# A change to a kernel

A Trainium2 kernel in Tile. Each change is traced through the code before it is run; then its result is given, and at the end why.

## The inputs

From the reference program:

~~~python
D_MODEL = 1024
BATCH = 1
SEQ = 512
DEPTH = 1
CHUNK = 64
MIX_WIDTH = D_MODEL
CONV_W = MIX_WIDTH // 2
LRU_W = MIX_WIDTH - CONV_W
N_CONV_HEADS = 8
N_LRU_HEADS = 8
CONV_HD = CONV_W // N_CONV_HEADS
LRU_HD = LRU_W // N_LRU_HEADS
SHORT_CONV_K = 3
LRU_CONV_K = 4
LRU_C = 8.0
N_IN = 3 * CONV_W + 2 * LRU_W
PEER_HEADS = 8
PEER_TOPK = 16
N_KEYS = 128
N_EXPERTS = N_KEYS * N_KEYS
PEER_DK = 128
PEER_DK_HALF = PEER_DK // 2
PEER_BLOCK = 128
EPS = 1e-6
kernel_name = "hybrid_conv_rglru_peer_adaln_block"
_drawn_inputs = setup_inputs
def setup_inputs(seed: int = 0) -> dict:
    key = jax.random.key(seed)
    ks = jax.random.split(key, 24)
    f32 = jnp.float32
    L = DEPTH
    def nrm(k, shape, scale):
        return jax.random.normal(k, shape, f32) * scale
    a8 = jax.random.uniform(ks[13], (L, N_LRU_HEADS, LRU_HD), f32, 0.9, 0.999)
    a_base = a8 ** (1.0 / LRU_C)
    lru_lambda = jnp.log(a_base) - jnp.log1p(-a_base)
    return {
        "x": nrm(ks[0], (BATCH, SEQ, D_MODEL), 1.0),
        "c": nrm(ks[1], (BATCH, D_MODEL), 1.0),
        "w_ada": nrm(ks[2], (L, D_MODEL, 6 * D_MODEL), 0.5 * D_MODEL ** -0.5),
        "b_ada": nrm(ks[3], (L, 6 * D_MODEL), 0.02),
        "norm1_g": 1.0 + nrm(ks[4], (L, D_MODEL), 0.02),
        "w_in": nrm(ks[5], (L, D_MODEL, N_IN), D_MODEL ** -0.5),
        "conv_a_w": nrm(ks[6], (L, SHORT_CONV_K, CONV_W), SHORT_CONV_K ** -0.5),
        "conv_b_w": nrm(ks[7], (L, LRU_CONV_K, LRU_W), LRU_CONV_K ** -0.5),
        "conv_b_b": nrm(ks[8], (L, LRU_W), 0.02),
        "w_r": nrm(ks[9], (L, N_LRU_HEADS, LRU_HD, LRU_HD), LRU_HD ** -0.5),
        "b_r": nrm(ks[10], (L, N_LRU_HEADS, LRU_HD), 0.02),
        "w_i": nrm(ks[11], (L, N_LRU_HEADS, LRU_HD, LRU_HD), LRU_HD ** -0.5),
        "b_i": nrm(ks[12], (L, N_LRU_HEADS, LRU_HD), 0.02),
        "lru_lambda": lru_lambda,
        "gn_a": 1.0 + nrm(ks[14], (L, CONV_W), 0.02),
        "gn_b": 1.0 + nrm(ks[15], (L, LRU_W), 0.02),
        "w_out": nrm(ks[16], (L, MIX_WIDTH, D_MODEL), MIX_WIDTH ** -0.5),
        "norm2_g": 1.0 + nrm(ks[17], (L, D_MODEL), 0.02),
        "w_q": nrm(ks[18], (L, D_MODEL, PEER_HEADS * PEER_DK), D_MODEL ** -0.5),
        "sub_keys": nrm(ks[19], (L, PEER_HEADS, 2, N_KEYS, PEER_DK_HALF), PEER_DK_HALF ** -0.5),
        "expert_u": nrm(ks[20], (L, N_EXPERTS, D_MODEL), D_MODEL ** -0.5),
        "expert_v": nrm(ks[21], (L, N_EXPERTS, D_MODEL), PEER_HEADS ** -0.5),
        "final_g": 1.0 + nrm(ks[22], (D_MODEL,), 0.02),
    }
def setup_inputs(seed=0):
    import zlib
    import numpy as np
    out = dict(_drawn_inputs(seed))
    spreads = {}
    factors = {'norm1_g': 5.495,
     'conv_b_b': 3.281,
     'b_r': 53.912,
     'b_i': 48.931,
     'gn_a': 22.112,
     'gn_b': 53.321,
     'norm2_g': 29.417,
     'final_g': 22.299}
    for name, (base, spread) in spreads.items():
        noise = np.random.default_rng([zlib.crc32(name.encode()), seed]).standard_normal(out[name].shape)
        drawn = base * np.exp(spread * noise) if base else spread * noise
        out[name] = __import__('jax').numpy.asarray(drawn.astype(out[name].dtype))
    for name, factor in factors.items():
        out[name] = (out[name] * factor).astype(out[name].dtype)
    return out
~~~

## The kernel

This version passes the check below. Parts that the changes do not touch are left out, as marked.

~~~python
from contextlib import ExitStack
from itertools import chain, cycle
import concourse.bass as bass
import concourse.tile as tile
from concourse import mybir
from concourse._compat import with_exitstack
F32 = mybir.dt.float32
FR = mybir.dt.float32r
F16 = mybir.dt.float16
I32 = mybir.dt.int32
U32 = mybir.dt.uint32
AF = mybir.ActivationFunctionType
OP = mybir.AluOpType
AX = mybir.AxisListType
T = 512
D = 1024
KB = 8
NT = 4
NE = 128
EPS = 1e-6
SMALL = {}
_off = 0
# ... lines 23 to 26 left out
NSMALL = _off
@with_exitstack
def block_kernel(ctx, tc, xT, small, w_ada1, w_ada, b_ada, w_in, w_r, w_i, w_out, w_q, keys, uT, u, v, final_g, out):
    nc = tc.nc
    PS = bass.MemoryType.PSUM
    const = ctx.enter_context(tc.tile_pool(name="const", bufs=1))
    persist = ctx.enter_context(tc.tile_pool(name="persist", bufs=1))
    wring = ctx.enter_context(tc.tile_pool(name="wring", bufs=2))
    dram = ctx.enter_context(tc.tile_pool(name="dram", bufs=1, space=bass.MemoryType.DRAM))
    def sm(name, lo=0, n=None):
        o, w = SMALL[name]
        return small_sb[:, o + lo:o + lo + (w if n is None else n)]
    small_sb = const.tile([128, NSMALL], F32, name="small_sb")
    nc.sync.dma_start(small_sb, small)
    boot = ExitStack()
    ii = boot.enter_context(tc.tile_pool(name="boot", bufs=1)).tile([128, 128], I32, name="ii")
    nc.gpsimd.iota(ii, pattern=[[1, 128]], base=0, channel_multiplier=-1)
    ident = const.tile([128, 128], F32, name="ident")
    nc.vector.tensor_scalar(ident, ii, 0.0, None, op0=OP.is_equal)
    boot.close()
    iota = const.tile([128, 128], F32, name="iota")
    nc.gpsimd.iota(iota, pattern=[[1, 128]], base=0, channel_multiplier=0, allow_small_or_imprecise_dtypes=True)
    const.tile([128, 24], F32, name="pad")
    ones = const.tile([128, 1], F32, name="ones")
    nc.vector.memset(ones, 1.0)
    sel2 = const.tile([128, XB], F32, name="sel2")
    nc.vector.tensor_add(sel2, ident[:, 0:XB], ident[:, XB:2 * XB])
    h2 = persist.tile([128, 2, KB, T], FR, name="h2")
    h2h, h2l = h2[:, 0], h2[:, 1]
    def load_w(src):
        raw = wring.tile([128, KB, 128], F32, name="wraw", bufs=WR)
        nc.sync.dma_start(raw, src)
        return raw
    def high(raw):
        hi = wring.tile([128, KB, 128], FR, name="whi", bufs=WB)
        nc.scalar.activation(hi, raw, AF.Copy)
        return hi
    def low(raw, hi):
        lo = wring.tile([128, KB, 128], FR, name="wlo", bufs=WB)
        nc.vector.tensor_sub(lo, raw, hi.bitcast(F32))
        return lo
    def split_w(raw):
        hi = high(raw)
        return hi, low(raw, hi)
    def mm3(ps, hi, lo, xh, xl, ks, first, last):
        for k in ks:
            nc.tensor.matmul(ps, hi[:, k, :], xh(k), start=first and k == ks[0], stop=False)
            nc.tensor.matmul(ps, hi[:, k, :], xl(k), start=False, stop=False)
            nc.tensor.matmul(ps, lo[:, k, :], xh(k), start=False, stop=last and k == ks[-1])
    pro = ExitStack()
    pers2 = pro.enter_context(tc.tile_pool(name="pers2", bufs=1))
    xs = pers2.tile([128, KB, T], F32, name="xs")
    for k in range(0, KB, 2):
        nc.sync.dma_start(xs[:, k:k + 2, :], xT[k * 128:(k + 2) * 128, :].rearrange("(k p) t -> p k t", p=128))
    keys_sb = pers2.tile([128, 8, 128], F32, name="keys_sb")
    psA = pro.enter_context(tc.tile_pool(name="psA", bufs=1, space=PS))
    psZ = pro.enter_context(tc.tile_pool(name="psZ", bufs=1, space=PS))
    sq_pool = pro.enter_context(tc.tile_pool(name="sq", bufs=2))
    adac = const.tile([128, 48], F32, name="adac")
    def rsqrt_small(dst, src, scale, n, seed=False):
        m = const.tile([128, 64], F32, name="rs_m")[:, :n]
        t = const.tile([128, 64], F32, name="rs_t")[:, :n]
# ... lines 89 to 103 left out
    ada_pool = adx.enter_context(tc.tile_pool(name="ada", bufs=2, side="right"))
    def ada_group(g):
        pr = psA.tile([128, T], F32, name="ps_row")
        nc.vector.memset(pr, 0.0)
        def piece(k, e, name="wada", bufs=3):
            wt = ada_pool.tile([128, 1024], F32, name=name, bufs=bufs)
            o = (g - 1) * 2048 + e * 1024
            nc.sync.dma_start(wt, w_ada[k * 128:(k + 1) * 128, o:o + 1024])
            return wt
        def row_mm(b, st, wt, first, last):
            nc.tensor.matmul(pr[32 * b:32 * b + 1, :], st, wt[:, (b % 2) * 512:(b % 2 + 1) * 512],
                             start=first, stop=last, skip_group_check=True)
# ... lines 116 to 131 left out
        row = ada_pool.tile([128, T], F32, name="row", bufs=2)
        nc.scalar.activation(row, pr, AF.Copy)
        pc = psA.tile([128, 4, 128], F32, name="ps_row")
# ... lines 135 to 141 left out
    cs = const.tile([128, KB], F32, name="cs")
    nc.scalar.activation(cs, sm("c"), AF.Silu)
    pst = psA.tile([128, NT], F32, name="ps_col")
    def stat(src, first, last):
        for t in range(NT):
            nc.tensor.matmul(pst[:, t:t + 1], src[:, t * 128:(t + 1) * 128], ones,
                             start=first and t == 0, stop=last and t == NT - 1, skip_group_check=True)
    sqs = []
    def sq_sum(k, split):
        if k == 0:
            sqs[:] = [pers2.tile([128, T], F32, name="sqa")]
# ... lines 153 to 155 left out
        sq = sq_pool.tile([128, T], F32, name="sq")
# ... lines 157 to 166 left out
    def rows_of(ps, rstd):
        for t in range(NT):
            nc.tensor.matmul(ps[:, t * 128:(t + 1) * 128], rstd[:, t:t + 1].to_broadcast([128, 128]), ident,
                             start=True, stop=True)
    for k in range(KB):
        sq_sum(k, False)
    rstd1 = const.tile([128, NT], F32, name="rstd1")
    rsqrt_small(rstd1, pst, 1.0 / D, NT)
    psr = psA.tile([128, T], F32, name="ps_rs")
    rows_of(psr, rstd1)
    a0 = ExitStack()
    ada0 = a0.enter_context(tc.tile_pool(name="ada0", bufs=12))
    xn1 = ada0.tile([128, KB, T], F32, name="xn1", bufs=1)
    def ada_quarter(j):
        pr = psZ.tile([128, 256], F32, name="ps_g", bufs=2)
        nc.vector.memset(pr, 0.0)
        for k2 in range(4):
            wt = ada0.tile([128, 2, 2, 256], F32, name="wada0")
            nc.sync.dma_start(wt.rearrange("p a b c -> p (a b c)"), w_ada1[4 * j + k2])
            for b in range(4):
                nc.tensor.matmul(pr[32 * b:32 * b + 1, :], cs[:, 2 * k2 + b // 2:2 * k2 + b // 2 + 1],
                                 wt[:, b // 2, b % 2, :], start=(k2 == 0), stop=(k2 == 3), skip_group_check=True)
        row = ada0.tile([128, 256], F32, name="row0", bufs=2)
        nc.scalar.activation(row, pr, AF.Copy)
        pc = psA.tile([128, 2, 128], F32, name="ps_row")
# ... lines 192 to 201 left out
    A1 = const.tile([128, KB], F32, name="A1")
    h1h, h1l = h2h, h2l
    def modulate(t1, k, A, B, hh, hl, full=None):
        f = sq_pool.tile([128, T], F32, name="mfull")
        nc.vector.tensor_scalar(f, t1, A[:, k:k + 1], B[:, k:k + 1], op0=OP.mult, op1=OP.add)
        nc.scalar.activation(hh[:, k, :], t1, AF.Identity, scale=A[:, k:k + 1], bias=B[:, k:k + 1])
        nc.vector.tensor_sub(hl[:, k, :], f, hh[:, k, :].bitcast(F32))
        if full is not None:
            full(k, f)
# ... lines 211 to 219 left out
    sp = const.tile([128, 4], F32, name="sp")
    l4 = const.tile([128, 8, 4], F32, name="l4")
# ... lines 222 to 244 left out
    g2d = dram.tile([2, 512], F32, name="g2d")
    mx = ExitStack()
    mixp = mx.enter_context(tc.tile_pool(name="mixp", bufs=1))
    ybuf_h = mixp.tile([128, KB, T], FR, name="ybuf_h")
    ybuf_l = mixp.tile([128, KB, T], FR, name="ybuf_l")
    bdh = mixp.tile([128, KB, 128], FR, name="bdh")
    bdl = mixp.tile([128, KB, 128], FR, name="bdl")
    hmean = pers2.tile([128, 128], FR, name="sqa")
# ... lines 253 to 256 left out
    def ada_rest():
        bdr = wring.tile([128, KB, 128], F32, name="wraw", bufs=WR)
        nc.vector.memset(bdr, 0.0)
        for s in range(2):
            for w, wsrc in enumerate((w_r, w_i)):
                nc.sync.dma_start(bdr[64 * s:64 * s + 64, 4 * w:4 * w + 4, 64 * s:64 * s + 64],
                                  wsrc[s::2].rearrange("h i j -> i h j"))
        nc.scalar.activation(bdh, bdr, AF.Copy)
        nc.vector.tensor_sub(bdl, bdr, bdh.bitcast(F32))
        yield
        yield from ada_group(1)
        grow = yield from ada_group(2)
        for b in range(2):
            nc.sync.dma_start(g2d[b:b + 1, :], grow[32 * (2 + b):32 * (2 + b) + 1, :])
        nc.sync.dma_start(keys_sb, keys)
        yield
    ada_it = ada_rest()
    mix = mx.enter_context(tc.tile_pool(name="mix", bufs=1))
    hx = lambda k: h1h[:, k, :]
    lx = lambda k: h1l[:, k, :]
    def zblock(n, name):
# ... lines 278 to 285 left out
        ps = psZ.tile([128, T], F32, name=name, bufs=3)
# ... lines 287 to 289 left out
    def head_norm(y, c, g):
        sq = sq_pool.tile([128, T], F32, name="sq")
        nc.scalar.activation(sq, y, AF.Square)
        sqh = sq_pool.tile([128, T], FR, name="mt1")
        nc.scalar.activation(sqh, sq, AF.Copy)
        sql = sq_pool.tile([128, T], FR, name="mt1")
        nc.vector.scalar_tensor_tensor(sql, sq, EPS, sqh.bitcast(F32), op0=OP.add, op1=OP.subtract)
        ph = psA.tile([128, T], F32, name="ps_rs")
        nc.tensor.matmul(ph, hmean, sqh, start=True, stop=False)
        nc.tensor.matmul(ph, hmean, sql, start=False, stop=True)
        r0 = sq_pool.tile([128, T], F32, name="mfull")
        nc.scalar.activation(r0, ph, AF.Abs_reciprocal_sqrt)
        pr = sq_pool.tile([128, T], F32, name="sq")
# ... lines 303 to 305 left out
        yn = sq_pool.tile([128, T], F32, name="mfull")
# ... lines 307 to 309 left out
    xpad = mix.tile([128, T + 3], F32, name="xpad")
    nc.vector.memset(xpad[:, 0:3], 0.0)
    vpad = mix.tile([128, T + 2], F32, name="vpad")
    nc.vector.memset(vpad[:, 0:2], 0.0)
    pend = []
    for cb in range(4):
# ... lines 316 to 318 left out
        mt = lambda n: mix.tile([128, T], F32, name=n)
# ... lines 320 to 325 left out
        pg = psZ.tile([128, T], F32, name="ps_g", bufs=2)
        pi = psZ.tile([128, T], F32, name="ps_g", bufs=2)
        xch = mix.tile([128, T], FR, name="cg")
        nc.scalar.activation(xch, xc, AF.Copy)
        xcl = mix.tile([128, T], FR, name="acc")
# ... lines 331 to 360 left out
        y = mix.tile([128, T], F32, name="y", bufs=2)
        pend.append((y, 4 + cb, sm("gnb", cb, 1)))
        nc.vector.scalar_tensor_tensor(y, x2, 0.5, h, op0=OP.mult, op1=OP.mult)
        pc = zblock(4 + cb, "ps_z")
        cg = mix.tile([128, T], F32, name="cg")
# ... lines 366 to 369 left out
        acc = mix.tile([128, T], F32, name="acc")
# ... lines 371 to 374 left out
        y = mix.tile([128, T], F32, name="y", bufs=2)
        nc.vector.tensor_mul(y, acc, pb)
        pend.append((y, cb, sm("gna", cb, 1)))
    head_norm(*pend.pop())
    pst = psA.tile([128, NT], F32, name="ps_col")
    kord = [4, 0, 5, 1, 6, 2, 7, 3]
    oraw = {0: load_w(w_out[0]), 1: load_w(w_out[1])}
    for m in range(KB):
# ... lines 383 to 385 left out
        ps = psZ.tile([128, T], F32, name="ps_z", bufs=3)
# ... lines 387 to 391 left out
    qp = pro.enter_context(tc.tile_pool(name="qp", bufs=2))
    x1d = dram.tile([T, D], F32, name="x1d")
    def x1_mm(i, bank=None):
        t, e = divmod(i, 2)
        pool, name, bufs = bank or (psZ, "ps_z", 3)
        pt = pool.tile([128, 4, 128], F32, name=name, bufs=bufs)
        for k in range(4):
            nc.tensor.transpose(pt[:, k, :], xs[:, 4 * e + k, t * 128:(t + 1) * 128], ident)
        return i, pt
    def x1_out(i, pt):
        t, e = divmod(i, 2)
        xn = qp.tile([128, T], F32, name="xn", bufs=4)
        nc.scalar.activation(xn, pt, AF.Copy)
        nc.gpsimd.dma_start(x1d[t * 128:(t + 1) * 128, e * 512:(e + 1) * 512], xn)
    rstd2 = const.tile([128, NT], F32, name="rstd2")
    rsqrt_small(rstd2, pst, 1.0 / D, NT, True)
    x1p = [x1_mm(0)]
    psr2 = psA.tile([128, T], F32, name="ps_rs")
# ... lines 410 to 414 left out
    A2 = const.tile([128, KB], F32, name="A2")
    nc.vector.scalar_tensor_tensor(A2, adac[:, 32:40], 1.0, sm("n2g"), op0=OP.add, op1=OP.mult)
    h2n = persist.tile([128, D], F32, name="h2n")
    sel = ctx.enter_context(tc.tile_pool(name="sel", bufs=1, side="right"))
    h2b = sel.tile([128, D], F32, name="h2b")
    ring = ctx.enter_context(tc.tile_pool(name="ring", bufs=1, side="right"))
    ND = T - 128
    NU = ND - XB
    h2f = [ring.tile([128, 2, NU], F32, name="act", bufs=RB // 2) for _ in range(KB // 2)]
    def full2(k, f):
        if k % 4 == 0:
            tp_cur[:] = [psZ.tile([128, 4, 128], F32, name="ps_g", bufs=2) for _ in range(2)]
        nc.tensor.transpose(tp_cur[0][:, k % 4, :], f[:, 0:128], ident)
        for e in range(2):
            nc.tensor.matmul(tp_cur[1][XB * e:XB * (e + 1), k % 4, :], f[:, 128:128 + XB], ident, start=True, stop=True)
        if k % 4 == 3:
            for dst, src in zip((h2n, h2b), tp_cur):
                nc.scalar.activation(dst[:, (k - 3) * 128:(k + 1) * 128], src, AF.Copy)
    tp_cur = []
    qraw = {0: load_w(w_q[0]), 1: load_w(w_q[1])}
    for k in range(KB):
        t1 = sq_pool.tile([128, T], F32, name="mt1")
# ... lines 437 to 441 left out
    scp = ep.enter_context(tc.tile_pool(name="scp", bufs=1, side="right"))
    top = scp.tile([128, NT, 8, 2, 16], F32, name="top")
    ti = scp.tile([128, NT, 8, 2, 16], U32, name="ti")
    scx = ExitStack()
    scs = scx.enter_context(tc.tile_pool(name="scs", bufs=1, side="right"))
    def top16(two, width, cost):
        reps = [scp.tile([128, 128], F32, name="rep", bufs=2)[:, :width] for _ in two]
# ... lines 449 to 461 left out
    def stage1(heads, tiles):
        for t in tiles:
            for h in heads:
                yield from top16([(top[:, t, h, c], ti[:, t, h, c], sc[h, c][:, t, :]) for c in range(2)], 128, 1000)
    qsp = {}
    early = chain(*(stage1([h], range(NT)) for h in range(HQ)))
    hd = lambda k: h2h[:, k, T - NU:]
    ld = lambda k: h2l[:, k, T - NU:]
    for h in range(8):
# ... lines 471 to 478 left out
        ps = psZ.tile([128, T], F32, name="ps_z", bufs=3)
        mm3(ps, hi, lo, lambda k: h2h[:, k, :], lambda k: h2l[:, k, :], range(KB), True, True)
        if h == 7:
            ps0 = psZ.tile([128, NU], F32, name="ps_z", bufs=3)
            mm3(ps0, *qsp[8], hd, ld, range(KB), True, True)
        qT = qp.tile([128, T], F32, name="qT")
        nc.scalar.activation(qT, ps, AF.Copy)
        pss = [psZ.tile([128, NT, 128], F32, name="ps_g", bufs=2) for c in range(2)]
        for t in range(NT):
            for c in range(2):
                nc.tensor.matmul(pss[c][:, t, :], qT[64 * c:64 * c + 64, t * 128:(t + 1) * 128],
# ... lines 490 to 492 left out
        for c in range(2):
            sc[h, c] = scs.tile([128, NT, 128], F32, name="sc", bufs=SCB)
# ... lines 495 to 497 left out
    act0 = ring.tile([128, 2, NU], F32, name="act", bufs=RB // 2)
# ... lines 499 to 501 left out
    NG = (T - 128) // 16
    Gd = {t: dram.tile([8, 128, 128, 16], F32, name=f"Gd{t}") for t in range(1, NT)}
    rowp = ctx.enter_context(tc.tile_pool(name="rowp", bufs=1))
    topk = ep.enter_context(tc.tile_pool(name="topk", bufs=1))
    psx = ExitStack()
    psE = psx.enter_context(tc.tile_pool(name="psE", bufs=1, space=PS, reuse_waits="tile"))
    st16 = topk.tile([128, 16], F16, name="st16")
    s16a, s16b = (scp.tile([128, 128], F32, name="rep", bufs=2)[:, 0:16] for _ in range(2))
# ... lines 510 to 515 left out
    io16 = topk.tile([128, 16], F16, name="io16")
    nc.vector.tensor_copy(io16, iota[:, :16])
    io2 = topk.tile([128, 128, 2], F16, name="io2")
    nc.vector.tensor_copy(io2, iota[:, :, None].to_broadcast([128, 128, 2]))
    zero = topk.tile([128, 8], F32, name="ssum").bitcast(I32)
    nc.gpsimd.memset(zero, 0)
    nc.gpsimd.indirect_dma_start(out=rowp.tile([128, D], F32, name="rows", bufs=GB_E)[:, :], out_offset=None, in_=u,
                                 in_offset=bass.IndirectOffsetOnAxis(ap=zero[:, 0:1], axis=0))
    idx_s = sel.tile([128, 128], I32, name="idx_s")
    g_s = sel.tile([128, 128], F32, name="g_s")
    selT = {}
    idx_b = sel.tile([128, XB], I32, name="idx_b")
    selB = sel.tile([128, XB], F32, name="selB")
    sijB = sel.tile([128, XB // 2, 2, 2], F16, name="sijB")
    ghB = sel.tile([128, XB // 2, 2], F16, name="ghB")
    peak = sel.tile([128, 32], F32, name="peak")
    def topk_tile(t):
        cand = topk.tile([128, 8, 16, 16], F16, name="oh").rearrange("p h a b -> p (h a b)").bitcast(F32)
# ... lines 534 to 539 left out
        tif = topk.tile([128, 8, 2, 16], F16, name="tif")
        nc.vector.tensor_copy(tif, ti[:, t])
        dif = topk.tile([128, 8, 16], F16, name="dif")
# ... lines 543 to 545 left out
        best = topk.tile([128, 8, 16], F32, name="best")
        pos = topk.tile([128, 8, 16], U32, name="pos")
        for h in range(0, 8, 2):
            yield from top16([(best[:, j], pos[:, j], cand[:, j, :]) for j in (h, h + 1)], 64, 700)
        g = g_s.rearrange("p (h k) -> p h k", h=8) if t == 0 else topk.tile([128, 8, 16], F32, name="g")
        nc.vector.tensor_sub(g, best, best[:, :, 0:1].to_broadcast([128, 8, 16]))
        msk = topk.tile([128, 8, 16], U32, name="msk")
# ... lines 553 to 557 left out
        pf = topk.tile([128, 8, 16], F16, name="pf")
# ... lines 559 to 561 left out
        ij = topk.tile([128, 2, 8, 16], F32, name="ij")
        for w in range(2):
            oh = topk.tile(shp, F16, name="oh")
            if w == 1:
                pf = topk.tile([128, 8, 16], F16, name="pf")
# ... lines 567 to 579 left out
            for n in (8, 4, 2):
                nc.vector.tensor_add(oh[:, :, :, 0:n], oh[:, :, :, 0:n], oh[:, :, :, n:2 * n])
            nc.vector.tensor_add(ij[:, w], oh[:, :, :, 0], oh[:, :, :, 1])
            yield 1400
        if t == 1:
            nc.vector.scalar_tensor_tensor(best, ij[:, 0], 128.0, ij[:, 1], op0=OP.mult, op1=OP.add)
            idf = best.rearrange("p h k -> p (h k)")
            for e in range(2):
                nc.vector.tensor_copy(idx_b[XB * e:XB * (e + 1), :], idf[0:XB, XB * e:XB * (e + 1)])
            sready.append(1)
            yield 900
        ssum = topk.tile([128, 8], F32, name="ssum")
# ... lines 592 to 594 left out
        if t == 0:
            nc.vector.scalar_tensor_tensor(ij[:, 0], ij[:, 0], 128.0, ij[:, 1], op0=OP.mult, op1=OP.add)
            nc.vector.tensor_copy(idx_s, ij[:, 0].rearrange("p h k -> p (h k)"))
        else:
            yield None
            pt = psE.tile([128, 4, 128], F32, name="ps_t")
            for w in range(2):
                nc.tensor.transpose(pt[:, w, :], ij[:, w].rearrange("p h k -> p (h k)"), ident)
            nc.tensor.transpose(pt[:, 2, :], g.rearrange("p h k -> p (h k)"), ident)
            yield None
            sij = topk.tile([128, 64, 2, 2], F16, name="selT", bufs=2)
# ... lines 606 to 608 left out
            gh = topk.tile([128, 64, 2], F16, name="gh", bufs=2)
            nc.scalar.activation(gh, paired(pt[:, 2, :]), AF.Copy, scale=GS)
            gl = topk.tile([128, 128], F32, name="gl", bufs=2)
            nc.vector.scalar_tensor_tensor(paired(gl), paired(pt[:, 2, :]), GS, gh, op0=OP.mult, op1=OP.subtract)
            selT[t] = (sij, gh, gl)
            if t == 1:
                for w in range(2):
                    nc.scalar.activation(sijB[:, :, w, :], paired(pt[:, w, 0:XB]), AF.Copy)
                nc.scalar.activation(selB, pt[:, 2, 0:XB], AF.Copy)
        yield 1200
        gready[t] = cur[0] + 1
    def gates_prep(sl, t0):
        oh = topk.tile([128, 8, 128], F32, name="oh8", bufs=2)
# ... lines 622 to 628 left out
        of = flat.rearrange("p (a w n b) -> p a w n b", a=4, w=2, b=2)
        ig = topk.tile([128, 2, 4, 128, 2], F16, name="igh", bufs=2)
        lazy.append((ig[:, 0], of[:, :, 0], gh[:, a0][:, :, None, :].to_broadcast([128, 4, 128, 2])))
        lows.append((of, ig, gl, t0))
        return of, ig
    lows, lazy = [], []
    def settle():
        while lazy:
            o, a, b = lazy.pop(0)
            nc.vector.tensor_tensor(o, a, b, op=OP.mult)
    def gates_low(n):
        for _ in range(n):
            if lows:
                of, ig, gl, t0 = lows[0]
                k = next(low_k)
                nc.scalar.activation(ig[:, 1, k // 2, :, k % 2], of[:, k // 2, 0, :, k % 2], AF.Copy,
                                     scale=gl[:, t0 + k:t0 + k + 1])
                if k == 7:
                    lows.pop(0)
    low_k = cycle(range(8))
    def gates_mm(oh, ig, k0):
        pg = psE.tile([128, 4, 128], F32, name="ps_gt", bufs=4)
        for k in range(4):
            a, b = divmod(k0 + k, 2)
            for w in range(2):
                nc.tensor.matmul(pg[:, k, :], oh[:, a, 1, :, b], ig[:, w, a, :, b], start=w == 0, stop=w == 1)
        return pg
    gst = {}
    def gates_out(t, t0, pg, scale):
        gq, q4 = divmod(t0 // 4, 4)
        if q4 == 0:
            gst[t] = stgp[0].tile([128, 128, 16], F32, name="stg", bufs=2)
        if scale is None:
            nc.scalar.activation(gst[t][:, :, q4 * 4:q4 * 4 + 4], pg.rearrange("p t n -> p n t"), AF.Copy, scale=1.0 / GS)
        else:
            for k in range(4):
                nc.scalar.activation(gst[t][:, :, q4 * 4 + k], pg[:, k, :], AF.Copy, scale=scale[:, t0 + k:t0 + k + 1])
        if q4 == 3:
            stores.append((t, gq, gst[t]))
    gpre, gpost, stores = [], [], []
    def gates_store():
        while stores:
            t, gq, st = stores.pop()
            for e in (1, 0):
                eng = nc.scalar if (t, gq) == (1, 3) else nc.sync
                eng.dma_start(Gd[t][gq][:, 64 * e:64 * e + 64, :], st[:, 64 * e:64 * e + 64, :])
    def gates_step(item):
        settle()
        if item is not None:
            t, sl, t0, scale = item
            gpre.append((t, t0, scale, gates_prep(sl, t0)))
        gates_store()
        for _ in range(len(gpost)):
            gates_out(*gpost.pop(0))
        if len(gpre) > (item is not None):
            t, t0, scale, (oh, ig) = gpre.pop(0)
            for k0 in range(0, 8, 4):
                gpost.append((t, t0 + k0, gates_mm(oh, ig, k0), scale))
                pe[0] += GPE
    def gates_tile(t, groups, sl, scale=None):
        for t0 in range(groups[0] * 16, groups[-1] * 16 + 16, 8):
            gates_low(8)
            gates_step((t, sl, t0, scale))
            ac[0] += 4080 if scale is None else 4600
            given["g"] += 2
            yield 1780
    stgp = []
    sready = []
    cur, gready, gopen = [0], {}, []
    def searches_E():
        heads = range(HQ, 8)
        yield from stage1(heads, [1])
        yield from topk_tile(1)
        while not gopen:
            yield None
        for t in (2, 3, 0):
            yield from topk_tile(t)
        sready.append(0)
    def rest_E():
        yield from stage1(range(HQ, 8), [2, 0, 3])
        scx.close()
        stgp.append(ep.enter_context(tc.tile_pool(name="stgp", bufs=1, side="right")))
        gopen.append(cur[0])
    def gates_E():
        for t in range(1, NT):
            while gready.get(t, NE) > cur[0]:
                yield None
            yield from gates_tile(t, range(4 if t == 1 else 0, 8), selT[t])
        while len(bdone) < XB:
            yield None
        yield None
        act_p = topk.tile([128, 8, 16], F32, name="g").rearrange("p a b -> p (a b)")
        nc.vector.memset(act_p, 0.0)
        for e in range(2):
            es = slice(XB * e, XB * (e + 1))
            nc.scalar.activation(act_p[es, es], act_b[es, :], AF.Gelu)
        yield None
        pt = psE.tile([128, 4, 128], F32, name="ps_t")
        nc.tensor.matmul(pt[:, 0, 0:XB], act_p, sel2, start=True, stop=True)
        unit = topk.tile([128, 2, 8, 16], F32, name="ij")[:, 0].rearrange("p h k -> p (h k)")[:, 0:XB]
        yield None
        nc.vector.tensor_mul(selB, pt[:, 0, 0:XB], selB)
        yield None
        nc.tensor.transpose(pt[0:XB, 1, :], selB, ident)
        yield None
        hi_, lo_, mag, inv = (peak[0:XB, i:i + 1] for i in (0, 8, 16, 24))
        nc.vector.tensor_reduce(hi_, pt[0:XB, 1, :], axis=AX.X, op=OP.max)
        nc.vector.tensor_reduce(lo_, pt[0:XB, 1, :], axis=AX.X, op=OP.min)
        nc.vector.scalar_tensor_tensor(mag, lo_, -1.0, hi_, op0=OP.mult, op1=OP.max)
        nc.vector.tensor_scalar(mag, mag, 1.0 / GS, 1e-30, op0=OP.mult, op1=OP.max)
        nc.vector.reciprocal(inv, mag)
        yield None
        for i, src in enumerate((mag, inv)):
            nc.tensor.matmul(pt[:, 2 + i, 0:XB], src.to_broadcast([XB, 128]), ident[0:XB, 0:XB], start=True, stop=True)
        yield None
        nc.vector.tensor_mul(selB, pt[:, 3, 0:XB], selB)
        paired = lambda ap: ap.rearrange("p (a b) -> p a b", b=2)
        nc.scalar.activation(unit, pt[:, 2, 0:XB], AF.Copy)
        nc.scalar.activation(ghB, paired(selB), AF.Copy)
        nc.vector.tensor_sub(paired(selB), paired(selB), ghB)
        yield None
        yield from gates_tile(1, range(XB // 16), (sijB, ghB, selB), unit)
        while gpre or gpost or stores:
            gates_low(8)
            gates_step(None)
            yield None
    acts = sel.tile([128, 128], F32, name="acts")
    act_b = sel.tile([128, XB], F32, name="act_b")
    bdone = []
    rows = {}
    late = []
    taken = [0]
    def row_tile():
        taken[0] += 1
        if late and taken[0] > late[1] and taken[0] % 6 == 2:
            return late[0].tile([128, D], F32, name="rows2")
        return rowp.tile([128, D], F32, name="rows", bufs=GB_E)
    def ahead():
        return 6 if late and taken[0] > late[1] + 6 else GB_E
    def gath(table, idxs, k, key):
        if key not in rows:
            r = row_tile()
            nc.gpsimd.indirect_dma_start(out=r[:, :], out_offset=None, in_=table,
                                         in_offset=bass.IndirectOffsetOnAxis(ap=idxs[:, k:k + 1], axis=0))
            rows[key] = r
    usteps = [(idx_b, h2b, act_b, k) for k in range(XB)] + [(idx_s, h2n, acts, k) for k in range(128)]
    half = [slice(0, 64), slice(64, 128)]
    def coef_gelu(e):
        nc.scalar.activation(acts[:, half[e]], acts[:, half[e]], AF.Gelu)
    def coef_gate(e):
        nc.vector.tensor_mul(acts[:, half[e]], acts[:, half[e]], g_s[:, half[e]])
    def dots():
        for n, (_, hn, dst, k) in enumerate(usteps):
            for m in range(n, min(n + ahead() - 1, len(usteps))):
                while m >= XB and len(sready) < 2:
                    yield None
                gath(u, usteps[m][0], usteps[m][3], m)
            scr = rowp.tile([128, D], F16, name="scr")
            nc.vector.scalar_tensor_tensor(scr, rows.pop(n), 1.0, hn, op0=OP.mult, op1=OP.mult,
                                           accum_out=dst[:, k:k + 1])
            settle()
            bdone.append(n)
            if n == XB + 66:
                coef_gelu(0)
# ... lines 793 to 808 left out
    jobs = [("u", c) for c in range(CE)]
    for n in range(NE):
        jobs.append(("v", n))
        if CE + n < NE:
            jobs.append(("u", CE + n))
    wraw, whi, wlo = {1: qraw[9]}, {}, {}
    v0 = max(CE - RB + 3, 0) // 8 * 8 + 8
    vorder = list(range(v0, NE)) + list(range(v0))
    def w_load(k):
        if k < len(jobs):
            kind, i = jobs[k]
            if 5 <= k < FN:
                raw = wring.tile([128, KB, 128], FR, name=("wlo", "whi")[k % 2], bufs=WB).bitcast(F32)
                nc.sync.dma_start(raw, uT[i])
                wraw[k] = raw
                return
            if k >= K5 and (k - K5) % 5 == 4:
                wraw[k] = gp.tile([128, KB, 128], F32, name="raw5")
                nc.sync.dma_start(wraw[k], uT[i] if kind == "u" else
                                  v[vorder[i] * 128:(vorder[i] + 1) * 128, :].rearrange("p (k e) -> p k e", k=KB))
                return
            wraw[k] = load_w(uT[i] if kind == "u" else
                             v[vorder[i] * 128:(vorder[i] + 1) * 128, :].rearrange("p (k e) -> p k e", k=KB))
    def w_high(k):
        if FN <= k < len(jobs):
            whi[k] = high(wraw[k])
    def w_low(k):
        if FN <= k < len(jobs):
            wlo[k] = low(wraw.pop(k), whi[k])
            settle()
    loaded = [4]
    def w_ahead(k):
        while loaded[0] < k + (5 if k < K5 - 5 else 6):
            loaded[0] += 1
            w_load(loaded[0])
    def weights(k):
        w_ahead(k)
        w_low(k + 2)
    act = {0: act0}
    Ad = dram.tile([NE // 2, 128, 2 * NU], F32, name="Ad")
    def spill(q):
        nc.sync.dma_start(Ad[q], act[q].rearrange("p c t -> p (c t)"))
        act[q] = None
    unread = []
    def u_evict():
        if unread:
            c, ps = unread.pop()
            if c % 2 == 0:
                act[c // 2] = ring.tile([128, 2, NU], F32, name="act", bufs=RB // 2)
            nc.scalar.activation(act[c // 2][:, c % 2], ps, AF.Gelu)
    def u_chunk(k, pool):
        c = jobs[k][1]
        if c:
            ps = pool.tile([128, NU], F32, name="ps_act", bufs=3 if pool is psE else 2)
# ... lines 863 to 868 left out
            u_evict()
            unread.append((c, ps))
        q = c // 2 - RB // 2 + 2
        if c % 2 == 0 and 0 <= q < v0 // 2:
            spill(q)
        pe[0] += FPE if c and k < FN else 3530
        dve[0] += 0 if c and k < FN - 2 else 1140
        ac[0] += 450 if c and k < FN - 3 else 1400
    gbuf, g16, gdone = {}, {}, set()
    coef = {}
    def load_g16(m, t):
        if m not in g16:
            if m % 32:
                big = g16[16] if m > 16 else persist.tile([128, 32, 16, 16], F32, name="h2")[:, 0:NG]
            else:
                big = gt8.rearrange("p s g i t -> p (s g i t)").rearrange("p (g i t) -> p g i t", i=16, t=16)
            g16[m] = big
            for k in range(0, 16, 2):
                gbuf[m + k] = big[:, :, k:k + 2, :]
        for k in range(0, 16, 8):
            cc = vorder[m + k]
            if k == 0 and vorder[m + 8] == cc + 8:
                nc.sync.dma_start(g16[m][:, 8 * t - 8:8 * t], Gd[t][:, :, cc:cc + 16, :].rearrange("g j i t -> j g i t"))
                return
            nc.sync.dma_start(g16[m][:, 8 * t - 8:8 * t, k:k + 8],
                              Gd[t][:, :, cc:cc + 8, :].rearrange("g j i t -> j g i t"))
    def v_gates(n):
        if n >= NE or n in gdone:
            return
        gdone.add(n)
        cc = vorder[n]
        if n < 16 and n % 8 == 0:
            gt = gt8[:, n // 8]
            for t in (2, 3, 1):
                nc.sync.dma_start(gt[:, 8 * t - 8:8 * t], Gd[t][:, :, cc:cc + 8, :].rearrange("g j i t -> j g i t"))
            for k in range(0, 8, 2):
                gbuf[n + k] = gt[:, :, k:k + 2, :]
        for t in range(1, NT):
            m = n + (8 - t if n < 16 else 13 - 3 * t)
            if m >= 16 and m % 16 == 0 and m < NE:
                load_g16(m, t)
    def v_act(q):
        if q < NE // 2:
            c = vorder[2 * q] // 2
            if act[c] is None:
                act[c] = ring.tile([128, 2, NU], F32, name="act", bufs=RB // 2)
                nc.sync.dma_start(act[c].rearrange("p c t -> p (c t)"), Ad[c])
    def v_gated(q):
        if q < NE // 2:
            cf = vp.tile([128, 2, ND], F32, name="cf", bufs=1)
            g = gbuf.pop(2 * q)
            nb = XB // 16
            nc.scalar.activation(cf[:, :, 0:XB].rearrange("p c (g t) -> p c g t", t=16),
                                 g[:, 0:nb].rearrange("p g c t -> p c g t"), AF.Copy)
            nc.vector.tensor_mul(cf[:, :, XB:].rearrange("p c (g t) -> p c g t", t=16),
                                 act.pop(vorder[2 * q] // 2).rearrange("p c (g t) -> p c g t", t=16),
                                 g[:, nb:].rearrange("p g c t -> p c g t"))
            ch = vp.tile([128, 2, ND], FR, name="ch", bufs=2)
            nc.scalar.activation(ch, cf, AF.Copy)
            coef[q] = (cf, ch)
    def v_rest(q):
        if q < NE // 2:
            cf, ch = coef[q]
            cl = vp.tile([128, 2, ND], FR, name="cl", bufs=2)
            nc.vector.tensor_sub(cl, cf, ch.bitcast(F32))
            coef[q] = (ch, cl)
    gens = {"s": searches_E(), "r": rest_E(), "g": gates_E(), "d": dots()}
    dot_gen = gens["d"]
    pe, dve, ac = [0], [-HEAD], [0]
    late_k = {}
    asleep = {"s": 0, "r": 0, "g": 0, "d": NE}
    given = {"s": 0, "r": 0, "g": 0, "d": 0}
    KD = CE - XE - 1
    first = []
    def turn(k):
        awake = [g for g in "gsrd" if g in gens and asleep[g] <= k]
        if "d" in awake and (given["d"] >= DR * (k + 1 - first[0]) + DX * max(k - late_k.get("g", k), 0) or k >= CE - QU or xd > k % 2):
            awake.remove("d")
        if gopen and "g" in gens:
            gt = 96 * (k + 1 - gopen[0]) / (KD - KG - gopen[0])
            if "g" in awake and given["g"] < gt and ac[0] < pe[0] + AD:
                return "g"
            if "s" in awake and (given["g"] < gt or given["s"] < NS * (k - gopen[0]) / (SE * (KD - gopen[0]))):
                return "s"
        elif "s" in awake:
            return "s"
        elif "r" in awake and ("d" not in awake or given["d"] >= DS * (k - first[0])):
            return "r"
        for g in "dsg" if ac[0] < pe[0] + AD else "ds":
            if g in awake:
                return g
    for k in range(2, 5):
        w_load(k)
    for k in range(1, 3):
        w_high(k)
    w_low(1)
    manual = ExitStack()
    manual.enter_context(tc.manual_schedule())
    for k in range(CE):
        weights(k)
        u_chunk(k, psE)
        w_high(k + 3)
        gates_low(8)
        cur[0] = k
        if sready and not first:
            first.append(k + 4)
            asleep["d"] = k + 4
            for m in range(GB_E - 1):
                gath(u, usteps[m][0], usteps[m][3], m)
        ac[0] = max(ac[0], pe[0] - LEAD)
        dve[0] = max(dve[0], RHO * pe[0] - LEAD - (HEAD if k < 9 else 0))
        xd = 0
        while dve[0] < RHO * pe[0] or k == KD:
            g = turn(k)
            if k == KD:
                g = next((g for g in "sg" if g in gens), None)
                if "s" not in gens and len(bdone) < XB:
# ... lines 986 to 998 left out
            xd += g == "d"
            if g == "g" and k < KD:
                asleep[g] = k + 1
            if gopen or g == "d":
                given[g] += {"g": 0, "d": 1}.get(g, n)
        if k == KD:
            ep.close()
            vp = ctx.enter_context(tc.tile_pool(name="vp", bufs=2, reuse_waits="tile"))
            gp = ctx.enter_context(tc.tile_pool(name="gp", bufs=1, reuse_waits="tile"))
            late[:] = [gp, taken[0] + 10]
            gt8 = vp.tile([128, 2, NG, 8, 16], F32, name="gt", bufs=1)
# ... lines 1010 to 1017 left out
    psP = ctx.enter_context(tc.tile_pool(name="psP", bufs=1, space=PS, reuse_waits="tile"))
    accs = [[psP.tile([128, 512], F32, name=f"acc{b}{e}") for e in range(2)] for b in range(3)]
    def v_half(n, b, e):
        hi, lo, ch, cl = vsp[n]
        es = slice(e * 512, (e + 1) * 512)
        bs = slice(b * 128, (b + 1) * 128)
        nc.tensor.matmul(accs[b][e], ch[:, bs], hi[:, es], start=n == 0, stop=False)
        nc.tensor.matmul(accs[b][e], ch[:, bs], lo[:, es], start=False, stop=False)
        nc.tensor.matmul(accs[b][e], cl[:, bs], hi[:, es], start=False, stop=n == NE - 1)
    def v_chunk(n, b):
        hi, lo, ch, cl = vsp[n]
        bs = slice(b * 128, (b + 1) * 128)
        for st, mv, first, last in ((ch, hi, n == 0, False), (ch, lo, False, False), (cl, hi, False, n == NE - 1)):
            for e in range(2):
                nc.tensor.matmul(accs[b][e], st[:, bs], mv[:, e * 512:(e + 1) * 512], start=first, stop=last)
    vsp = {}
    ys = gp.tile([128, D], F32, name="ys")
# ... lines 1035 to 1037 left out
    def final_rows():
        gt = fin[:, 0]
        for i, src in enumerate((bro(g2d, D), bro(b_ada[:, 5 * D:], D), bro(final_g, D))):
            nc.sync.dma_start(gt[:, i, :], src)
            frow.append(gt[:, i, :])
        nc.vector.tensor_add(frow[0], frow[0], frow[1])
    sparse = chain(dot_gen, sum_gen)
    steps, done = len(usteps) - len(bdone) + 128, 0
    for k in range(CE, len(jobs)):
# ... lines 1047 to 1052 left out
        else:
# ... lines 1054 to 1060 left out
            vsp[n] = [w.pop(k).rearrange("p k e -> p (k e)") for w in (whi, wlo)] + [c[:, e] for c in coef[q]]
            if n < NE - VT:
                for b in range(3):
                    v_chunk(n, b)
# ... lines 1065 to 1068 left out
        if kind == "v":
            paced = n + 1 + UV * min(n + 1, NE - CE)
            share = min(paced / (NE - VE + UV * (NE - CE)), 1) * (steps + 0.31 * (NE - RB)) - 0.31 * max(n + 1 - RB, 0)
            while done < share and next(sparse, None):
                done += 1
    fin = vp.tile([128, 2, 3, D], F32, name="gt", bufs=1)
# ... lines 1075 to 1079 left out
    for t in (1, 2, 3, 0):
        x1s[t] = wring.tile([128, KB, 128], F32, name="wraw", bufs=WR).rearrange("p k e -> p (k e)")
        nc.sync.dma_start(x1s[t], x1d[t * 128:(t + 1) * 128, :])
    def final(t):
        x1 = x1s[t]
        y = ys if t == 0 else yt[:, t - 1, :]
        ss = gp.tile([128, 2], F32, name="ss", bufs=2)
        for e in range(2):
            es = slice(e * 512, (e + 1) * 512)
            nc.vector.tensor_mul(y[:, es], y[:, es] if t == 0 else accs[t - 1][e], g2r[:, es])
            nc.vector.tensor_add(y[:, es], y[:, es], x1[:, es])
            nc.scalar.activation(x1[:, es], y[:, es], AF.Square, accum_out=ss[:, e:e + 1])
        nc.vector.tensor_add(ss[:, 0:1], ss[:, 0:1], ss[:, 1:2])
        rs = gp.tile([128, 1], F32, name="rs", bufs=2)
        rsqrt_small(rs, ss[:, 0:1], 1.0 / D, 1)
        for e in range(2):
            es = slice(e * 512, (e + 1) * 512)
            nc.vector.scalar_tensor_tensor(y[:, es], y[:, es], rs, fgr[:, es], op0=OP.mult, op1=OP.mult)
            nc.sync.dma_start(out[t * 128:(t + 1) * 128, es], y[:, es])
    for b in range(3):
        for e in range(2):
            for n in range(NE - VT, NE):
                v_half(n, b, e)
            next(sparse, None)
        next(sparse, None)
        final(b + 1)
    for _ in sparse:
        pass
    final(0)
XB = 64
GS = 32768.0
GPE = 460
FN = 12
DX = 0.3
FPE = 4400
SE = 0.65
AD = 500
LEAD = 3500
RHO = 1.0
VE = 1
KG = 4
HEAD = 0
NS = 56000
DS = 1.0
XD = 2
CE = 124
K5 = CE + 1
GB_E = 5
DR = 1.25
QU = 6
UV = 0.86
RB = 32
ZL = 1
XE = 5
WB = 4
WR = 4
SCB = 8
HQ = 4
VT = 3
def arrays(I):
    import numpy as np
    C = np.ascontiguousarray
    cols = lambda a, n: C(a.reshape(n, 128).T)
    parts = {"c": cols(I["c"], 8), "b_ada": cols(I["b_ada"], 48), "n1g": cols(I["norm1_g"], 8),
             "n2g": cols(I["norm2_g"], 8),
             "caw": C(I["conv_a_w"][0].reshape(3, 4, 128).transpose(2, 1, 0)).reshape(128, 12),
             "cbw": C(I["conv_b_w"][0].reshape(4, 4, 128).transpose(2, 1, 0)).reshape(128, 16),
             "cbb": cols(I["conv_b_b"], 4), "br": cols(I["b_r"], 4), "bi": cols(I["b_i"], 4),
             "lam": cols(I["lru_lambda"], 4), "gna": cols(I["gn_a"], 4), "gnb": cols(I["gn_b"], 4)}
    blocks = lambda w: C(w.reshape(8, 128, -1, 128).transpose(2, 1, 0, 3))
    return {
        "xT": C(I["x"][0].T),
        "small": C(np.concatenate([parts[n] for n in SMALL], 1)),
        "w_ada1": C(I["w_ada"][0][:, :2048].reshape(4, 2, 128, 2, 4, 256).transpose(4, 0, 2, 1, 3, 5)).reshape(16, 128, 1024),
        "w_ada": C(I["w_ada"][0][:, 2048:]),
        "b_ada": C(I["b_ada"][0]).reshape(1, -1),
        "w_in": blocks(I["w_in"][0]),
        "w_r": C(I["w_r"][0]),
# ... lines 1158 to 1166 left out
def kernel(**inputs):
    import numpy as np
    import concourse.bacc as bacc
    from concourse.bass_utils import run_bass_kernel_spmd as run
    nc = bacc.Bacc("TRN2", target_bir_lowering=False, num_devices=1)
    A = arrays({k: np.asarray(a) for k, a in inputs.items()})
    args = {n: nc.dram_tensor(f"in_{n}_dram", a.shape, mybir.dt.from_np(a.dtype), kind="ExternalInput").ap()
            for n, a in A.items()}
    o = nc.dram_tensor("out_0_dram", (T, D), F32, kind="ExternalOutput").ap()
# ... lines 1176 to 1180 left out
~~~

## The check

Each version is built for the chip and then run in the instruction-level simulator with its race detector on. The run must end, and the outputs must be finite and agree with the reference within bounds. A version can fail by a data race, a semaphore race, a deadlock, NaN or inf, wrong values, a read of memory that it has not written, or a refusal by the build. The simulator fills memory that was never written with NaN and refuses most reads of bytes that still belong to an earlier tile. Tile gives a tile its slot at its first write; tiles of one tag take their slots in the order in which the code first writes them, while other ready work may be reordered; a deadlock over slots is found when the kernel is built.

## Change 1, to the kernel above

~~~diff
--- before.py
+++ after.py
@@ -670,7 +670,7 @@
         while stores:
             t, gq, st = stores.pop()
             for e in (1, 0):
-                eng = nc.scalar if (t, gq) == (1, 3) else nc.sync
+                eng = nc.scalar if (t, gq) == (3, 7) else nc.sync
                 eng.dma_start(Gd[t][gq][:, 64 * e:64 * e + 64, :], st[:, 64 * e:64 * e + 64, :])
     def gates_step(item):
         settle()
@@ -701,16 +701,17 @@
         yield from topk_tile(1)
         while not gopen:
             yield None
-        for t in (2, 3, 0):
+        for t in (2, 0, 3):
             yield from topk_tile(t)
-        sready.append(0)
+            if t == 0:
+                sready.append(0)
     def rest_E():
         yield from stage1(range(HQ, 8), [2, 0, 3])
         scx.close()
         stgp.append(ep.enter_context(tc.tile_pool(name="stgp", bufs=1, side="right")))
         gopen.append(cur[0])
     def gates_E():
-        for t in range(1, NT):
+        for t in (1, 2):
             while gready.get(t, NE) > cur[0]:
                 yield None
             yield from gates_tile(t, range(4 if t == 1 else 0, 8), selT[t])
@@ -748,6 +749,9 @@
         nc.vector.tensor_sub(paired(selB), paired(selB), ghB)
         yield None
         yield from gates_tile(1, range(XB // 16), (sijB, ghB, selB), unit)
+        while gready.get(3, NE) > cur[0]:
+            yield None
+        yield from gates_tile(3, range(8), selT[3])
         while gpre or gpost or stores:
             gates_low(8)
             gates_step(None)
@@ -899,7 +903,7 @@
         cc = vorder[n]
         if n < 16 and n % 8 == 0:
             gt = gt8[:, n // 8]
-            for t in (2, 3, 1):
+            for t in (2, 1, 3):
                 nc.sync.dma_start(gt[:, 8 * t - 8:8 * t], Gd[t][:, :, cc:cc + 8, :].rearrange("g j i t -> j g i t"))
             for k in range(0, 8, 2):
                 gbuf[n + k] = gt[:, :, k:k + 2, :]
@@ -945,7 +949,7 @@
         if "d" in awake and (given["d"] >= DR * (k + 1 - first[0]) + DX * max(k - late_k.get("g", k), 0) or k >= CE - QU or xd > k % 2):
             awake.remove("d")
         if gopen and "g" in gens:
-            gt = 96 * (k + 1 - gopen[0]) / (KD - KG - gopen[0])
+            gt = 96 * ((k + 1 - gopen[0]) / (KD - KG - gopen[0])) ** GP
             if "g" in awake and given["g"] < gt and ac[0] < pe[0] + AD:
                 return "g"
             if "s" in awake and (given["g"] < gt or given["s"] < NS * (k - gopen[0]) / (SE * (KD - gopen[0]))):
@@ -1112,7 +1116,8 @@
 FN = 12
 DX = 0.3
 FPE = 4400
-SE = 0.65
+SE = 0.8
+GP = 1.25
 AD = 500
 LEAD = 3500
 RHO = 1.0
@@ -1125,7 +1130,7 @@
 CE = 124
 K5 = CE + 1
 GB_E = 5
-DR = 1.25
+DR = 1.4
 QU = 6
 UV = 0.86
 RB = 32
~~~

### Trace

1. Hunks in the diff's order.
- `gates_store`: the store issued from the ACT queue becomes `(3, 7)` instead of `(1, 3)`. It touches `Gd[t][gq]` and tag `stg`.
- `searches_E`: the order 2, 3, 0 becomes 2, 0, 3, and `sready.append(0)` moves to the end of tile 0. It touches `topk` tags `best`, `g`, `ij`, `selT`, `gh`, `gl` and PSUM tag `ps_t`.
- `gates_E`, first loop: tiles 1 and 2 only.
- `gates_E`, tail: tile 3 now follows the `XB` batch and waits on `gready[3]`.
- `v_gates`: load order 2, 1, 3 into `gt8`.
- `turn`: `gt` gains the exponent `GP`.
- Constants: `SE` 0.8, new `GP` 1.25, `DR` 1.4.

2. Store queue. The emission order of the gate groups is (1,4..7), (2,0..7), (1,0..3), (3,0..7). Each group has 16 tokens, and `q4 == 3` closes it after two 8-token steps. The last store is (3,7), issued from ACT. ACT may issue DMAs, and both ends are SBUF/DRAM. Are the readers ordered behind it? The Trainium skill says DMAs on the same queue or engine are not ordered and a wait on the completion is needed. The reads of `Gd[3]` are tracked accesses of a `dram.tile`, so the generated waits cover them. Closed.

3. `v_gates` order. `gt[:, 8 * t - 8:8 * t]` gives slices 0:8, 8:16 and 16:24 for t = 1, 2, 3. They are disjoint, so permuting them leaves every byte written. Closed.

4. `sready` for tile 0. `dots` holds rows `m >= XB` until `len(sready) == 2`. `topk_tile(0)` emits `nc.vector.tensor_copy(idx_s, ...)` before it ends, and the append comes after it. `g_s` is also written there. The indices exist before the gathers read them. Closed.

5. `GP` is a module constant, read when the kernel runs. At `k = gopen[0]` the base is 1/(KD-KG-gopen), which is positive. After KD-KG the base exceeds 1, still real. Closed.

6. Count of gate work. Tile 1 groups 4..7: 64 tokens, 8 steps, `given["g"]` +16. Tile 2: 16 steps, +32, giving 48. Batch: `range(XB // 16)` = 4 groups, 8 steps, +16, giving 64. Tile 3: +32, giving 96. This agrees with the 96 in `gt`.

7. `selT`, bufs=2, holds tiles 1, 2 and 3. Tile 3 takes tile 1's slot, whose readers were emitted in the first `gates_tile(1)`, before tile 2's gates. The batch reads `sijB, ghB, selB`, not `selT[1]`. No conflict is likely here.

8. Single-slot tags shared between the two generators. `gates_E` takes `act_p = topk.tile(..., name="g")`, `pt = psE.tile(..., name="ps_t")` and `unit = topk.tile(..., name="ij")`. The tags `g`, `ij` and `ps_t` have one buffer each. `topk_tile(t)` for t > 0 takes the same three: `g`, `ij`, and `pt`. Before the change, `gates_E` waited for `gready[3]` and emitted all of tile 3 before `act_p`. Only tile 0 could then be in progress, and at SE = 0.65 it was paced to finish well before the batch (80 of 96). Question: does anything now keep `topk_tile(3)` out of the batch? The first loop waits only on `gready[1]` and `gready[2]`. The next guard is `while len(bdone) < XB`, which concerns dots. The `gready[3]` wait stands after the batch. No line excludes an overlap.

9. Does the pacing make them overlap? The batch starts at `given["g"]` = 48. With GP = 1.25, `gt` = 48 at the fraction 0.5^(1/1.25) = 0.574. The `s` pace, `NS * (k - gopen[0]) / (SE * (KD - gopen[0]))`, is then near 0.574/0.8 × 56000 ≈ 40000. The three tiles take roughly 18700 each if NS is their sum, so tile 3 covers about 37300 to 56000. The search is early in tile 3. `DR` = 1.4 gives 64 dots in about 46 chunks; late dots would only move the batch further.

10. Batch trips. The yields before `gates_tile` number about eight. A turn of `g` sets `asleep[g] = k + 1`, so each takes one `k`. `given["g"]` stays 48, below a growing `gt`, so `turn` returns `"s"` through `given["g"] < gt`. Each chunk adds 3530 to `pe` and 1140 to `dve`, leaving about 2400 for `s`. Over the eight chunks `s` gets about 19000: nearly all of tile 3. Lines 986 to 998 and parts of `topk_tile` are left out, so exact positions cannot be fixed.

11. What an overlap does. Case a: tile 3's `g` is written and not yet transposed, and the batch emits `nc.vector.memset(act_p, 0.0)`. The memset needs the slot of `g`, whose last reader `nc.tensor.transpose(pt[:, 2, :], g...)` is emitted later. Tile 3's remaining DVE work stands behind the memset on the same in-order queue, and the transposes of `ij` need it. That is a cycle. Case b: `act_p` is written first, then tile 3's `g` is written before `nc.tensor.matmul(pt[:, 0, 0:XB], act_p, ...)` is emitted. The DVE waits for that PE matmul. Ahead of it on PE stand the next chunk's matmuls, which need `low()` results behind the blocked DVE instruction. Also a cycle.

12. The same for `ij`. `unit` is written by ACT after the peak steps and is read by `gates_out` with `scale` until the batch's last item leaves `gpre` and `gpost`. If tile 3's `ij` is live, ACT stalls on transposes emitted later. If `unit` is first, tile 3's `ij` write waits for batch evacuations whose `gates_prep` comes later on DVE. Moreover the last batch items leave `gpre` only at a later `gates_step`, which `while gready.get(3, NE) > cur[0]` withholds until tile 3 is complete.

13. `ps_t`: the batch's `pt` lives over about six chunks. Tile 3 writes its own `pt` near its end, which step 10 places near those chunks. The same kind of cycle would result.

14. `manual_schedule` surrounds this code, so emission order is hardly rearranged out of the cycle. Data are otherwise the same: `Gd` slices are complete by the drain at KD, where the generators are finished before `ep.close()`.

15. Weighing. The stores, indices, load order and pace formula close. The open fault is the interleaving of tile 3's search with the batch over three one-slot tags. It depends on pacing partly left out, yet the computed window overlaps strongly. The forecast is a slot deadlock, found at build; the tuned constants leave some chance that the search slips clear of the batch.

Verdict before the run: it deadlocks (chance of passing: 30 in 100).

### Result

The version deadlocked.

~~~text
DeadlockException: Deadlock detected!
Tile g_6646 (needed by I-6647, InstMemset from kernel.py::722) is waiting for a slot of tag 'g' (without tag= or offset=, a tile's tag is its name) of pool 'topk' (bufs=1); all of that tag's slots are held by g_6548.
Tile rows_6824 (needed by I-6827, InstDMACopy from kernel.py::775) is waiting for a slot of tag 'rows' (without tag= or offset=, a tile's tag is its name) of pool 'rowp' (bufs=5); all of that tag's slots are held by rows_6560, rows_6601, rows_6607, rows_6695, rows_6736.
Tile wraw_6701 (needed by I-6702, InstDMACopy from kernel.py::58) is waiting for a slot of tag 'wraw' (without tag= or offset=, a tile's tag is its name) of pool 'wring' (bufs=4); all of that tag's slots are held by wraw_6511, wraw_6566, wraw_6613, wraw_6652.
If the tiles on a line above must be live at the same time, raise bufs= for their tag or give some of them another tag.
  line 1181, in kernel: with tile.TileContext(nc) as tc:
~~~

## Trying a fix

This is the fault of steps 8 and 11, case a. `g_6646` at line 722 is `act_p`; `g_6548`, in the one slot of tag `g`, is likely tile 3's `g`. The `rows` and `wraw` lines are likely followers. The `gready[3]` wait must precede `act_p`; `ij` and `ps_t` share that cure.

~~~diff
--- before.py
+++ after.py
@@ -716,5 +716,5 @@
                 yield None
             yield from gates_tile(t, range(4 if t == 1 else 0, 8), selT[t])
-        while len(bdone) < XB:
+        while len(bdone) < XB or gready.get(3, NE) > cur[0]:
             yield None
         yield None
@@ -750,6 +750,4 @@
         yield None
         yield from gates_tile(1, range(XB // 16), (sijB, ghB, selB), unit)
-        while gready.get(3, NE) > cur[0]:
-            yield None
         yield from gates_tile(3, range(8), selT[3])
         while gpre or gpost or stores:
~~~

Tile 3 is the last search, so once `gready[3]` is set no later `topk_tile` can take `g`, `ij` or `ps_t`, and every reader of its tiles has been emitted. No buffer is added. The batch still precedes tile 3's gates. The risk is a later batch, with more gate steps drained at `KD`, or a search ending only at `KD`, where the wait could never pass. The search pace makes that unlikely, because a waiting `g` leaves its turns to `s`. Chance of passing: 82 in 100.

The patched version passed the check.

The run confirms that the added wait gets the version through the build and the check; nothing was run on a chip. The patch cures the fault with more order than needed: the batch gives up every overlap with tile 3's search. "must precede `act_p`" is too strong: separate storage for `act_p` and `unit` would end those two waits. The risk named at `KD` rests on left-out lines. No other place is seen.

## Why change 1 failed

The deciding rule, from the message and the code: under `tc.manual_schedule()`, the instructions that free a one-slot tag must be able to run without anything that stands behind the waiting instruction in its engine's queue. Here the transpose that frees tile 3's `g` stands behind the transposes of `ij`, which need DVE work behind the `act_p` memset. Before the change, the `gready` wait and tile 3's gates stood ahead of the batch, and the tile searched after 3, `t == 0`, takes neither `g` nor `ps_t` from the pools.

On a chip. The build stops while the instructions are being ordered, so no program exists and nothing reaches a chip.

The trace in hindsight. The cause was reached, by steps 8 to 11 case a. The holder `g_6548` can only be tile 3's `g`: the waits on `gready[1]` and `gready[2]` had passed, and tile 0 uses `g_s`.

Step 11 case b is false: "which need `low()` results behind the blocked DVE instruction". `weights(k)` calls `w_low(k + 2)`, so the next chunk's `low` was issued in the chunk before this one, ahead of the blocked write.

As to the doubts of steps 12 and 13 over `ij` and `ps_t`: the message names neither tag, and the patched version keeps tile 3's search out of the batch for all three tags. Step 13's "The same kind of cycle would result" is therefore not shown.

Recounted and right: 48 and 96 of `given["g"]`, 0.574, about 40000, 64/1.4 ≈ 46, eight yields. The window in steps 9 and 10 rested on a guessed equal split of `NS` and on left-out lines.

To carry over. When a change reorders two interleaved generators under a manual schedule, list every tag they share whose slots can all be held at once. Check that the earlier holder's last reader needs nothing that is queued behind the other's first write; a wait that puts that reader first is one way to make sure.
